# A change to a kernel

A Trainium2 kernel in raw Bass. Each change is traced through the code before it is run; then its result is given, and at the end why.

## The inputs

From the reference program:

~~~python
D_MODEL = 1024
BATCH = 1
SEQ = 256
DEPTH = 1
MIX_WIDTH = D_MODEL
HEAD_DIM = 64
RWKV_WIDTH = MIX_WIDTH // 2
RWKV_HEADS = RWKV_WIDTH // HEAD_DIM
MOBA_WIDTH = MIX_WIDTH - RWKV_WIDTH
MOBA_HEADS = MOBA_WIDTH // HEAD_DIM
DECAY_LORA = 64
ICLR_LORA = 64
GATE_LORA = 128
DECAY_SCALE = math.exp(-0.5)
GN_EPS = 64e-5
MOBA_BLOCK = 256
MOBA_TOPK = 3
MOBA_Q_CHUNK = 32
MEM_LEN = 256
XATTN_HEADS = 4
XATTN_HEAD_DIM = D_MODEL // XATTN_HEADS
D_FF = 4 * D_MODEL
NORM_EPS = 1e-6
RWKV_IN = 3 * RWKV_WIDTH + DECAY_LORA + ICLR_LORA + GATE_LORA
MOBA_IN = 3 * MOBA_WIDTH
IN_WIDTH = RWKV_IN + MOBA_IN
kernel_name = "hymba_rwkv7_moba_xattn_sqrelu"
_drawn_inputs = setup_inputs
def setup_inputs(seed: int = 0) -> dict:
    key = jax.random.key(seed)
    ks = jax.random.split(key, 26)
    L = DEPTH
    f32 = jnp.float32
    nrm = lambda k, shape, s: jax.random.normal(k, shape, f32) * s
    return {
        "x": nrm(ks[0], (BATCH, SEQ, D_MODEL), 1.0),
        "mem": nrm(ks[1], (BATCH, MEM_LEN, D_MODEL), 1.0),
        "norm_mix": 1.0 + nrm(ks[2], (L, D_MODEL), 0.02),
        "w_in": nrm(ks[3], (L, D_MODEL, IN_WIDTH), D_MODEL ** -0.5),
        "rwkv_mu": jax.random.uniform(ks[4], (L, RWKV_IN), f32),
        "rwkv_w0": jax.random.uniform(ks[5], (L, RWKV_WIDTH), f32, -3.0, 1.0),
        "rwkv_w_up": nrm(ks[6], (L, DECAY_LORA, RWKV_WIDTH), 0.1 * DECAY_LORA ** -0.5),
        "rwkv_a0": nrm(ks[7], (L, RWKV_WIDTH), 0.1),
        "rwkv_a_up": nrm(ks[8], (L, ICLR_LORA, RWKV_WIDTH), 0.1 * ICLR_LORA ** -0.5),
        "rwkv_g_up": nrm(ks[9], (L, GATE_LORA, RWKV_WIDTH), GATE_LORA ** -0.5),
        "rwkv_k_k": 0.85 + nrm(ks[10], (L, RWKV_WIDTH), 0.02),
        "rwkv_k_a": 1.0 + nrm(ks[11], (L, RWKV_WIDTH), 0.02),
        "rwkv_r_k": nrm(ks[12], (L, RWKV_HEADS, HEAD_DIM), 0.1),
        "rwkv_ln_w": 1.0 + nrm(ks[13], (L, RWKV_WIDTH), 0.02),
        "rwkv_ln_b": nrm(ks[14], (L, RWKV_WIDTH), 0.01),
        "w_mix_out": nrm(ks[15], (L, MIX_WIDTH, D_MODEL), MIX_WIDTH ** -0.5),
        "norm_xattn": 1.0 + nrm(ks[16], (L, D_MODEL), 0.02),
        "norm_mem": 1.0 + nrm(ks[17], (L, D_MODEL), 0.02),
        "w_xq": nrm(ks[18], (L, D_MODEL, D_MODEL), D_MODEL ** -0.5),
        "w_xkv": nrm(ks[19], (L, D_MODEL, 2 * D_MODEL), D_MODEL ** -0.5),
        "w_xo": nrm(ks[20], (L, D_MODEL, D_MODEL), D_MODEL ** -0.5),
        "norm_ffn": 1.0 + nrm(ks[21], (L, D_MODEL), 0.02),
        "w_ff1": nrm(ks[22], (L, D_MODEL, D_FF), D_MODEL ** -0.5),
        "w_ff2": nrm(ks[23], (L, D_FF, D_MODEL), D_FF ** -0.5),
        "norm_final": 1.0 + nrm(ks[24], (D_MODEL,), 0.02),
    }
def setup_inputs(seed=0):
    import zlib
    import numpy as np
    out = dict(_drawn_inputs(seed))
    spreads = {}
    factors = {'norm_mix': 3.729,
     'rwkv_w_up': 8.0,
     'rwkv_a0': 3.055,
     'rwkv_a_up': 3.557,
     'rwkv_k_k': 200.0,
     'rwkv_k_a': 6.699,
     'rwkv_ln_w': 49.143,
     'rwkv_ln_b': 172.425,
     'norm_xattn': 8.0,
     'norm_mem': 8.0,
     'norm_ffn': 16.98,
     'norm_final': 23.547}
    for name, (base, spread) in spreads.items():
        noise = np.random.default_rng([zlib.crc32(name.encode()), seed]).standard_normal(out[name].shape)
        drawn = base * np.exp(spread * noise) if base else spread * noise
        out[name] = __import__('jax').numpy.asarray(drawn.astype(out[name].dtype))
    for name, factor in factors.items():
        out[name] = (out[name] * factor).astype(out[name].dtype)
    return out
~~~

## The kernel

This version passes the check below. Parts that the changes do not touch are left out, as marked.

~~~python
import math
from contextlib import ExitStack
import concourse.bass as bass
from concourse import mybir
D, T, M = 1024, 256, 256
KT = D // 128
RW, NH, HD = 512, 8, 64
NP = RW // 128
CH, BLK = 32, 16
NCH = T // CH
NG, NU = 4, 16
DECAY = math.exp(-0.5)
GN_EPS, NORM_EPS = 64e-5, 1e-6
XH, XD = 4, 256
NF = 8
# ... lines 16 to 43 left out
OUTS = []
# ... lines 45 to 48 left out
FIRST = {_x[3]: _o for _o, _x in reversed(list(enumerate(OUTS)))}
KIND = {_x[3]: [_o for _o, _y in enumerate(OUTS) if _y[3] == _x[3]] for _x in OUTS}
LAST = {_x[3]: _o for _o, _x in enumerate(OUTS)}
QUARTERS = []
# ... lines 53 to 65 left out
BEGUN, DONE = {}, {}
for _q, (_s, _) in enumerate(QUARTERS):
    BEGUN.setdefault(_s, _q)
    DONE[_s] = _q
ENDS = {DONE[_x[2]]: _o for _o, _x in enumerate(OUTS)}
AFTER = {_q + 1: _o for _q, _o in ENDS.items()}
def nth(o):
    return sum(x[3] == OUTS[o][3] for x in OUTS[:o])
# ... lines 74 to 81 left out
def in_order(do):
# ... lines 83 to 125 left out
    for i, stage in enumerate((do.states_out, do.center, do.deviation, do.normalize, do.gate)):
        stage()
        do.dense(FILL_END[i])
        if i == 1:
            do.pair_turn(NP - 1)
            do.dense(1)
            do.pair_values(NP - 1)
    do.dense(PHASE["mix"] - do.at())
    for j in range(4):
        if j == 3:
            do.rms(2)
        do.dense(FILL_MIX[j])
        do.operand("mix", j)
    for i in range(XH + 1):
        do.dense(FILL_CROSS[i][0])
# ... lines 141 to 144 left out
        do.dense(FILL_CROSS[i][1])
        if i:
            do.weigh(i - 1)
        do.dense(FILL_CROSS[i][2])
        if i >= 2:
            do.values(i - 2)
        do.dense(FILL_CROSS[i][3])
    do.turn(XH - 1)
    do.values(XH - 1)
    do.dense(PHASE["xo"] - do.at())
    do.dense(4)
    do.rms(3)
    for i in range(4):
        do.dense(6)
        do.residual(i)
    do.dense(len(QUARTERS) - do.at())
    do.finish()
PHASE = {_x[3]: 2 * (_x[2] + 1) for _x in OUTS}
class Parts:
    def __init__(self, dense, at, **parts):
        self.dense, self.at = dense, at
# ... lines 166 to 193 left out
def build(nc, io, out):
# ... lines 195 to 197 left out
    with ctx:
        def sb(name, shape, dt=f32):
            return ctx.enter_context(nc.sbuf_tensor(name, shape, dt))
        def sem(name):
            return ctx.enter_context(nc.semaphore(name))
        def flat(x):
            return x.rearrange("p a t -> p (a t)")
        def by_token(x):
            return flat(x).rearrange("p (n c) -> p n c", n=NT)
# ... lines 207 to 214 stand in the diff
        zT = sb("zT", [128, 14, T])
        mqk = sb("mqk", [128, 8, T])
        mval = sb("mval", [128, NT, RW])
        xkey = sb("xkey", [128, KT, M])
# ... lines 219 to 221 left out
        prob, probT = [flat(x[:, :, :])[:, 0:512].rearrange("p (n c) -> p n c", n=NT) for x in (prob2, probT2)]
        small = sb("small", [128, 16])
        s0 = sb("s0", [128, NP, T])
        s1 = sb("s1", [128, NP, T])
        s2 = sb("s2", [128, NP, T])
        s3 = sb("s3", [128, NP, T])
        s4 = sb("s4", [128, NP, T])
# ... lines 229 to 236 left out
        ident = sb("ident", [128, 128])
        ones = sb("ones", [128, 128])
# ... lines 239 to 248 left out
        reset = flat(X[:, :, :])[:, 0:NP * T]
        whole = flat(X[:, :, :])[:, 1024:1024 + 7 * 128].rearrange("p (m c) -> p m c", m=7)
        halves = flat(neu[:, 4, :, :])[:, 0:7 * 2 * CH].rearrange("p (m a t) -> p m a t", m=7, a=2)
        PHI = flat(X[:, :, :])[:, 0:6 * 256].rearrange("p (c h k) -> p c h k", c=6, h=NP)
        powers = [flat(neu[:, i, :, :]).rearrange("p (u t) -> p u t", u=NU) for i in range(5)]
        first_side = neu[:, 0:4, :, :].rearrange("p a j t -> p (a j) t")
        carried = [x[:, :, :].rearrange("p a t -> p (a t)").rearrange("p (u k) -> p u k", u=8) for x in (s3, s4)]
# ... lines 256 to 258 left out
        hwide = AR[:, 2:4, :, :, :].rearrange("p a n b t -> p (a n b t)")
        lora_up = flat(U[:, 0:4, :])
        gate_up = AR[:, 0, :, :, :].rearrange("p n a t -> p (n a t)")
        xqT = zT[:, 0:8, :]
        sq_out = neu[:, :, :, :].rearrange("p a b c -> p (a b c)")[:, 0:D]
# ... lines 264 to 275 stand in the diff
        act_sums, act_root, dve_diag, pe_spread_rms = sem("act_sums"), sem("act_root"), sem("dve_diag"), sem("pe_spread_rms")
        dve_copy, act_rest, act_factor, dve_tails, dve_R = (
            sem(n) for n in ("dve_copy", "act_rest", "act_factor", "dve_tails", "dve_R"))
        params_in, lora_in, gate_in, out_done = sem("params_in"), sem("lora_in"), sem("gate_in"), sem("out_done")
        hi_done, lo_done, dense_mm, out_taken = sem("hi_done"), sem("lo_done"), sem("dense_mm"), sem("out_taken")
        pool_const, pool_link, act_link, dve_link = sem("pool_const"), sem("pool_link"), sem("act_link"), sem("dve_link")
        pe_params, dve_params = sem("pe_params"), sem("dve_params")
# ... lines 283 to 289 stand in the diff
        pe_spread, dve_kk_all, dve_A, dve_B = sem("pe_spread"), sem("dve_kk_all"), sem("dve_A"), sem("dve_B")
        dve_keys, dve_reads = sem("dve_keys"), sem("dve_reads")
        pe_bonus, dve_bonus = sem("pe_bonus"), sem("dve_bonus")
        pe_btok, act_btok, dve_ktok, pe_vtok, act_vtok = sem("pe_btok"), sem("act_btok"), sem("dve_ktok"), sem("pe_vtok"), sem("act_vtok")
        pe_mats, dve_mats, pe_nmat, dve_nmat = sem("pe_mats"), sem("dve_mats"), sem("pe_nmat"), sem("dve_nmat")
# ... lines 295 to 315 left out
        dve_ln_b, gain_in, pe_resid, act_resid = sem("dve_ln_b"), sem("gain_in"), sem("pe_resid"), sem("act_resid")
# ... lines 317 to 321 left out
        def pair(x):
            return x.rearrange("p (a t) -> p a t", a=2)
# ... lines 324 to 335 left out
        def tokens_of(n):
            return slice(128 * n, 128 * n + 128)
# ... lines 338 to 348 left out
        def op_no(what, j):
            return {"x": 0, "mem": 4, "mix": 8, "xo": 12}[what] + j
# ... lines 351 to 354 left out
        def _(sp):
            sp.dma_start(prow[0:8, :], io["norm_mix"].rearrange("l (r p) -> (l r) p", p=128)).then_inc(mix_in, 16)
            x = io["x"].rearrange("b (n p) d -> p (b n) d", p=128)
            first = io["w_in"].rearrange("l (k p) n -> p (l k) n", p=128)
            first_to = raw[:, 0, :].rearrange("p (k c) -> p k c", k=8)
            for half in range(2):
                c, k = slice(512 * half, 512 * half + 512), slice(4 * half, 4 * half + 4)
                sp.dma_start(stage[0][:, :, c], x[:, :, c]).then_inc(x_in[half], 16)
                sp.dma_start(first_to[:, k, :], first[:, k, UNITS[0][3]:UNITS[0][3] + 256]).then_inc(first_in[half], 16)
# ... lines 364 to 381 left out
            for u in range(2, len(UNITS)):
                load_unit(u)
                if u == NRAW - 1:
                    sp.dma_start(stage[1], io["mem"].rearrange("b (n p) d -> p (b n) d", p=128)).then_inc(mem_in, 16)
# ... lines 386 to 396 left out
        def _(pool):
            n = [0]
            def link(ins):
                n[0] += 1
                ins.then_inc(pool_link, 1)
                pool.wait_ge(pool_link, n[0])
# ... lines 403 to 408 left out
            nc.gpsimd.memset(ones[:, :], 1.0 / D).then_inc(pool_const, 1)
# ... lines 410 to 441 left out
            for count, what in enumerate(("mix", "xo")):
                for j in range(4):
                    pool.wait_ge(out_taken, FIRST[what] + j + 1)
# ... lines 445 to 456 left out
        def _(pe):
            mm, turn_op = nc.tensor.matmul, nc.tensor.transpose
            pe.wait_ge(pool_const, 1)
            at = [0]
            def quarter(q):
                s, part = QUARTERS[q]
                what, _, r, _, _ = UNITS[s // 2]
                if q == BEGUN[s]:
                    o = OUT_OF_HALF.get(s, 0)
                    if what != "f2" and s == OUTS[o][1] and o >= 2:
                        pe.wait_ge(out_taken, o - 1)
# ... lines 468 to 471 left out
                wh, wl = view(w_hi), view(w_lo)
# ... lines 473 to 477 left out
                opening = o and o - FIRST[what] <= (what in ("xo", "f1")) and s == OUTS[o][1]
                if what == "mix" and q == BEGUN[s] and s == OUTS[FIRST[what]][1]:
                    pe.wait_ge(dve_mixed, NP)
                b = dense_bank[o % 2]
                if what in ("mv", "xv"):
                    dst = b[:, 256 * part:256 * part + 256]
                    for k in range(4):
                        xk = 4 * (s % 2) + k
                        hi, lo = op_hi[which][:, xk, tokens_of(part)], op_lo[which][:, xk, tokens_of(part)]
                        mm(dst, hi, wh[:, k, :], start=(xk == 0), stop=False)
                        mm(dst, hi, wl[:, k, :], start=False, stop=False)
                        last = mm(dst, lo, wh[:, k, :], start=False, stop=(xk == KT - 1))
                    if q == DONE[s]:
                        last.then_inc(dense_mm, 1)
                    return
                if s < 2:
                    dst, c = first_out[part], slice(128 * part, 128 * part + 128)
                    for k in range(4):
                        xk = 4 * s + k
                        if part == 0 and k % 2 == 0:
                            pe.wait_ge(dve_op, xk // 2 + 1)
                        mm(dst, wh[:, k, c], op_hi[0][:, xk, :], start=(xk == 0), stop=False)
                        mm(dst, wh[:, k, c], op_lo[0][:, xk, :], start=False, stop=False)
                    if part == 0:
                        pe.wait_ge(lo_done, s + 1)
                    for k in range(4):
                        xk = 4 * s + k
                        last = mm(dst, wl[:, k, c], op_hi[0][:, xk, :], start=False, stop=(xk == KT - 1))
# ... lines 506 to 511 stand in the diff
                    if what == "mix" and s == OUTS[FIRST[what]][1] and k in (0, 2):
# ... lines 513 to 520 stand in the diff
                if q == DONE[s]:
                    last.then_inc(dense_mm, 1)
            def down(q, s, n, wh, wl):
                _, _, r, _, j = UNITS[s // 2]
# ... lines 525 to 530 stand in the diff
                    hi, lo = op_hi[1][:, xk, tokens_of(n)], op_lo[1][:, xk, tokens_of(n)]
                    first, final = g == 0 and i == 0 and k == 0, g == NF - 1 and i == 1 and k == 1
                    mm(dst[:, :], hi, wh[:, k, :], start=first, stop=False)
                    mm(dst[:, :], hi, wl[:, k, :], start=False, stop=False)
                    last = mm(dst[:, :], lo, wh[:, k, :], start=False, stop=final)
                if final:
                    last.then_inc(pe_acc, 1)
                elif q == DONE[s]:
                    last.then_inc(dense_mm, 1)
            def dense(n):
                for q in range(at[0], at[0] + n):
                    quarter(q)
                at[0] += n
            bank5 = [None]
            def residual(i):
                n, j = divmod(i, 2)
# ... lines 547 to 556 stand in the diff
                    pe.wait_ge(mix_in, 16)
                    turn_op(B[5][:, 0:8], prow[0:8, :], ident[0:8, 0:8]).then_inc(pe_params, 1)
                else:
                    pe.wait_ge(params_in, 16 * (len(PARAMS) - 1))
                    pe.wait_ge(dve_params, 1)
                    turn_op(B[5][:, 0:NROW], prow[0:NROW, :], ident[0:NROW, 0:NROW]).then_inc(pe_params, 1)
            def load(m, q):
# ... lines 564 to 571 left out
                if m and q >= 2:
                    pe.wait_ge(dve_op, 4 + q - 1)
                for a in range(2):
                    for n in range(NT):
                        last = turn_op(b[:, 256 * a + 128 * n:256 * a + 128 * n + 128],
                                       stage[m][:, n, 256 * q + 128 * a:256 * q + 128 * a + 128], ident[:, :])
                last.then_inc(pe_load, 1)
                if (m, q) == (1, 3):
                    bank5[0] = dve_op, 8
            def spread(m):
# ... lines 582 to 585 left out
                for n in range(NT):
                    last = mm(B[5][:, tokens_of(n)], ones[:, :], diagonal[m][:, n, :], start=True, stop=True)
                last.then_inc(pe_spread_rms, 1)
                bank5[0] = dve_rms, m + 1
            def rms(i):
# ... lines 591 to 593 left out
                if i == 2:
                    for a in range(2):
                        last = mm(B[5][:, 0:T], ones[:, :], square_sum[:, a, :], start=(a == 0), stop=(a == 1))
                    bank5[0] = act_rms, 1
# ... lines 598 to 604 stand in the diff
                pe.wait_ge(lora_in, 32)
                pe.wait_ge(act_gates, 1)
                pe.wait_ge(dve_op, 4)
                pe.wait_ge(dve_copy, 4)
                for lo in (0, 64):
                    for p in range(NP):
                        last = mm(B[lo // 32 + p // 2][:, (p % 2) * T:(p % 2) * T + T],
                                  lora_up[lo:lo + 64, tokens_of(p)], zT[lo:lo + 64, 12, :], start=True, stop=True)
                last.then_inc(pe_lora, 1)
            def head_sums(src, signal):
                for n in range(NT):
                    for p in range(NP):
                        c = NH * n + 2 * p
                        last = mm(B[0][:, c:c + 2], src[:, p, tokens_of(n)], ind[:, :], start=True, stop=True)
                last.then_inc(signal, 1)
            def spread_heads(banks, signal):
                for p in range(NP):
                    for n in range(NT):
                        c = NH * n + 2 * p
                        o = (p % 2) * T + 128 * n
                        last = turn_op(B[banks[p // 2]][:, o:o + 128],
                                       hwide[:, HD * c:HD * c + 128], ident[:, :])
                last.then_inc(signal, 1)
            def by_pair(banks, lhs, rhs, signal):
                for p in range(NP):
                    last = mm(B[banks[p // 2]][:, (p % 2) * T:(p % 2) * T + T], lhs(p), rhs(p), start=True, stop=True)
# ... lines 631 to 686 left out
            def right_side(g, b):
                n, first = g // 2, 4 * (g % 2)
# ... lines 689 to 825 left out
            def pair_scores(p):
                if p == 0:
                    pe.wait_ge(out_taken, FIRST["mq"] + 4)
# ... lines 829 to 843 left out
            def pair_values(p):
                if p == 0:
                    pe.wait_ge(out_taken, FIRST["mv"] + 2)
# ... lines 847 to 853 left out
            def scores(h):
                pe.wait_ge(out_taken, FIRST["xq"] + h + 1)
# ... lines 856 to 874 left out
            def values(h):
# ... lines 876 to 879 left out
                pe.wait_ge(out_taken, KIND["xv"][h] + 1)
# ... lines 881 to 893 left out
        def _(act):
# ... lines 895 to 898 left out
            def link(ins):
                links[0] += 1
                ins.then_inc(act_link, 1)
                act.wait_ge(act_link, links[0])
            def split_hi(s):
# ... lines 904 to 908 left out
                if s >= NSPLIT:
                    act.wait_ge(dense_mm, s - NSPLIT + 1)
                r, view = split_views(s)
                op(view(w_hi), r, ACT.Copy).then_inc(hi_done, 1)
            def quarter(q):
# ... lines 914 to 917 left out
                if q in ENDS and OUTS[ENDS[q]][3] == "f1":
                    take(ENDS[q])
            def follow(o):
                what, j = OUTS[o][3:5]
                if what == "z":
                    act.wait_ge(dve_params, 2)
                    act.wait_ge(out_taken, o + 1)
                    for a in range(2):
                        t = 2 * j + a
                        last = op(zT[:, t, :], tmp[:, 0, a * T:a * T + T], ACT.Copy, scale=onemu[:, t:t + 1])
                    last.then_inc(act_rest, 1)
                if what == "xo":
                    operand(what, j)
                if what == "f1":
                    hidden(o)
            def dense(n):
                for q in range(at[0], at[0] + n):
                    quarter(q)
                at[0] += n
            def operand(what, j):
                act.wait_ge(out_taken, FIRST[what] + j + 1)
                if what == "mix":
                    act.wait_ge(dense_mm, OUTS[LAST["mix"]][2] + 1)
                name = {"mix": "norm_xattn", "xo": "norm_ffn"}[what]
                for a in range(2):
                    last = op(op_hi[0][:, 2 * j + a, :], hT[:, 2 * j + a, :], ACT.Copy, scale=gain(name, 2 * j + a))
# ... lines 944 to 958 stand in the diff
                    act.wait_ge(pe_load, q + 1)
                    if q == 0:
                        act.wait_ge(dve_params, 1)
                else:
                    act.wait_ge(pe_load, n + 1)
                src = pair(load_bank(m, q)[:, :])
                for a in range(2):
                    last = op(op_hi[m][:, 2 * q + a, :], src[:, a, :], ACT.Copy,
# ... lines 967 to 970 left out
            def stats(m):
# ... lines 972 to 977 left out
                for n in range(NT):
                    last = op(sq_out, stage[m][:, n, :], ACT.Square, accum_out=row_sum[:, 2 * m + n:2 * m + n + 1])
                    if n == 0:
                        link(last)
# ... lines 982 to 985 left out
            def rms(i):
# ... lines 987 to 990 left out
                act.wait_ge(out_taken, FIRST["mix"] + 4)
                op(rinv[:, 0, :], B[5][:, 0:T], ACT.Sqrt, bias=eps[:, 0:1]).then_inc(act_rms, 1)
# ... lines 993 to 1022 left out
            def tokens():
                act.wait_ge(pe_btok, 1)
                op(btok[:, 0, :], B[0][:, :], ACT.Copy)
                op(btok[:, 1, :], B[1][:, :], ACT.Copy).then_inc(act_btok, 1)
            def bonus():
# ... lines 1028 to 1030 left out
                op(vtok[:, 1, :], B[2][:, :], ACT.Copy).then_inc(act_vtok, 1)
            def right_side(g, b):
                act.wait_ge(pe_right, g + 1)
                op(U[:, 4 * g:4 * g + 4, :], quad(B[b][:, :]), ACT.Copy).then_inc(act_right, 1)
            def square(i):
                if i == 0:
                    act.wait_ge(pe_square2, 1)
                    op(powers[2], by_unit(B[2][:, :]), ACT.Copy).then_inc(act_square2, 1)
                else:
                    right_side(0, 0)
            def fourth(i):
                if i < 2:
                    act.wait_ge(pe_fourth, i + 1)
                    op(powers[i], by_unit(B[1 + i][:, :]), ACT.Copy).then_inc(act_fourth, 1)
                if i == 1:
                    right_side(1, 0)
            def eighth(i):
                if i == 0:
                    act.wait_ge(pe_eighth, 1)
                    op(powers[2], by_unit(B[1][:, :]), ACT.Copy).then_inc(act_eighth, 1)
                right_side(2 + i, (3, 0)[i])
            def solve():
                for g in range(NG):
                    act.wait_ge(pe_solve, g + 1)
                    op(first_side[:, 4 * g:4 * g + 4, :], quad(B[g][:, :]), ACT.Copy).then_inc(act_solve, 1)
            def carry():
                for g in range(NG):
                    act.wait_ge(pe_carry, g + 1)
                    op(carried[g // 2][:, 4 * (g % 2):4 * (g % 2) + 4, :], quad(B[g][:, :]), ACT.Copy).then_inc(act_carry, 1)
            def outq(n):
# ... lines 1061 to 1063 left out
                for c in range(4):
                    if c >= 2:
                        act.wait_ge(dve_q, c - 1)
                    op(s0[:, :, :].rearrange("p a (n c t) -> p n a c t", n=NT, c=4)[:, :, :, c, :], by_side(B[c][:, 0:256]),
                       ACT.Copy).then_inc(act_out, 1)
# ... lines 1069 to 1077 left out
            def deviation():
                act.wait_ge(dve_center, 1)
                op(s1[:, :, :], s0[:, :, :], ACT.Square).then_inc(act_dev, 1)
                act.wait_ge(pe_var, 1)
                op(hsum[:, :], B[0][:, 0:NT * NH], ACT.Sqrt, scale=1.0 / HD, bias=eps[:, 1:2]).then_inc(act_std, 1)
            def gate():
                for b in range(2):
                    act.wait_ge(dve_gate, b + 1)
                    op(op_hi[0][:, 2 * b:2 * b + 2, :], s0[:, 2 * b:2 * b + 2, :], ACT.Copy).then_inc(act_gate, 1)
# ... lines 1087 to 1094 left out
            def pair_turn(p):
                for e in range(2):
                    act.wait_ge(pe_pairT, 2 * p + e + 1)
                    op(probT2[:, e, :], B[4 + e][:, 0:384], ACT.Copy).then_inc(act_pairT, 1)
            def pair_values(p):
                act.wait_ge(pe_mixed, p + 1)
                op(op_hi[0][:, 4 + p, :], B[4][:, 0:T], ACT.Copy).then_inc(act_mixed, 1)
# ... lines 1102 to 1107 left out
            def turn(h):
                act.wait_ge(pe_turn, h + 1)
                op(flat(probT[:, :, :]), B[5][:, :], ACT.Copy).then_inc(act_turn, 1)
            def values(h):
                act.wait_ge(pe_values, h + 1)
                op(op_hi[1][:, 2 * h:2 * h + 2, :], pair(B[4][:, :]), ACT.Copy).then_inc(act_values, 1)
# ... lines 1114 to 1120 stand in the diff
                    if i:
                        act.wait_ge(act_hsum, i)
                    op(sq_out[:, 0:512], h_tok[:, n, 512 * j:512 * j + 512], ACT.Square,
                       accum_out=sq_sum[:, i:i + 1]).then_inc(act_hsum, 1)
# ... lines 1125 to 1133 left out
                    op(out_half, out_half, ACT.Copy, scale=root[:, n:n + 1]).then_inc(act_final, 1)
            in_order(Parts(dense, lambda: at[0], load=load, stats=stats, rms=rms, gates=gates, rates=rates, operand=operand,
# ... lines 1136 to 1141 left out
        def _(dve):
            tt, ts, stt, cp = (nc.vector.tensor_tensor, nc.vector.tensor_scalar,
# ... lines 1144 to 1146 left out
            def link(ins):
                links[0] += 1
                ins.then_inc(dve_link, 1)
                dve.wait_ge(dve_link, links[0])
            def split_lo(s):
                dve.wait_ge(hi_done, s + 1)
                r, view = split_views(s)
                tt(view(w_lo), r, view(w_hi).bitcast(f32), ALU.subtract).then_inc(lo_done, 1)
# ... lines 1155 to 1170 left out
            def dense(n):
                for q in range(at[0], at[0] + n):
                    quarter(q)
                at[0] += n
            def take(o, what, j):
                dve.wait_ge(dense_mm, OUTS[o][2] + 1)
                src = pair(dense_bank[o % 2][:, :])
                if what in ("mix", "xo"):
# ... lines 1179 to 1182 left out
                    dve.wait_ge(out_taken, o)
                    tt(h, src, h, ALU.add).then_inc(out_taken, 1)
# ... lines 1185 to 1188 left out
                if what in ("mv", "xv"):
# ... lines 1190 to 1193 left out
                    last.then_inc(out_taken, 1)
                    return
                if what in ("z", "xk", "xv"):
                    dve.wait_ge(dve_rms, 2 if what in ("xk", "xv") else 1)
                if o == FIRST["xq"]:
                    dve.wait_ge(dve_rms, 3)
                    dve.wait_ge(act_mixed, NP)
                dst = {"mq": mqk, "xk": xkey, "xq": xqT}.get(what)
                dst = pair(tmp[:, 0, :]) if dst is None else dst[:, 2 * j:2 * j + 2, :]
                r = 1 if what in ("xk", "xv") else 0
                if o == 0:
                    tt(dst[:, 0, :], first_out[0], rinv[:, 0, :], ALU.mult)
                    tt(dst[:, 1, :], first_out[1], rinv[:, 0, :], ALU.mult).then_inc(out_taken, 1)
                    return
                tt(dst, src, rinv[:, r:r + 1, :].to_broadcast([128, 2, T]), ALU.mult).then_inc(out_taken, 1)
            def shift(n, j):
                dve.wait_ge(act_rest, n + 1)
                for a in range(2):
                    t = 2 * j + a
                    last = stt(out=zT[:, t, 1:T], in0=tmp[:, 0, a * T:a * T + T - 1], scalar=gain("rwkv_mu", t),
                               in1=zT[:, t, 1:T], op0=ALU.mult, op1=ALU.add)
                last.then_inc(dve_shift, 1)
            def operand(what, j):
                dve.wait_ge(act_op, op_no(what, j) + 1)
                name = {"mix": "norm_xattn", "xo": "norm_ffn"}[what]
                for a in range(2):
                    k = 2 * j + a
                    last = stt(out=op_lo[0][:, k, :], in0=hT[:, k, :], scalar=gain(name, k),
# ... lines 1222 to 1230 stand in the diff
                   ALU.subtract).then_inc(dve_hidden, 1)
            def params(part):
                dve.wait_ge(pe_params, part + 1)
                if part == 0:
                    cp(par[:, 0:8], B[5][:, 0:8]).then_inc(dve_params, 1)
                    return
                link(cp(par[:, 8:NROW], B[5][:, 8:NROW]))
                r = ROW["rwkv_mu"][0]
                ts(onemu[:, :], par[:, r:r + 14], -1.0, 1.0, ALU.mult, ALU.add)
                r = ROW["rwkv_k_a"][0]
                ts(one_k_a[:, :], par[:, r:r + NP], -1.0, 1.0, ALU.mult, ALU.add).then_inc(dve_params, 1)
                dve.wait_ge(dve_params, 2)
            def load(m, q):
# ... lines 1244 to 1248 left out
                src = pair(load_bank(m, q)[:, :])
                for a in range(2):
                    k = 2 * q + a
                    last = stt(out=op_lo[m][:, k, :], in0=src[:, a, :], scalar=gain(("norm_mix", "norm_mem")[m], k),
                               in1=op_hi[m][:, k, :].bitcast(f32), op0=ALU.mult, op1=ALU.subtract)
                last.then_inc(dve_op, 1)
                if m == 0 and q % 2:
                    split_lo(q // 2)
            def copies(half):
                for q in (2 * half, 2 * half + 1):
                    dve.wait_ge(pe_load, q + 1)
                    cp(hT[:, 2 * q:2 * q + 2, :], pair(B[q][:, :])).then_inc(dve_copy, 1)
            def diagonal_of(m):
                dve.wait_ge(act_root, m + 1)
                r = row_sum[:, 2 * m:2 * m + 2]
                link(nc.vector.reciprocal(r, r))
                for n in range(NT):
                    last = ts(diagonal[m][:, n, :], ident[:, :], row_sum[:, 2 * m + n:2 * m + n + 1], float(D), ALU.mult, ALU.mult)
                last.then_inc(dve_diag, 1)
            def spread_copy(m):
                dve.wait_ge(pe_spread_rms, m + 1)
                cp(rinv[:, m, :], B[5][:, 0:T]).then_inc(dve_rms, 1)
# ... lines 1271 to 1277 stand in the diff
                nc.vector.reciprocal(rinv[:, 0, :], rinv[:, 0, :]).then_inc(dve_rms, 1)
            def sums():
                dve.wait_ge(act_lora, 1)
                dve.wait_ge(pool_const, 2)
                link(nc.vector.tensor_tensor_scan(out=flat(s1[:, :, :]), data0=reset, data1=flat(s0[:, :, :]),
                                                  initial=0.0, op0=ALU.mult, op1=ALU.add))
                tt(s0[:, :, :], s1[:, :, :], s0[:, :, :], ALU.subtract).then_inc(dve_sums, 1)
            def widen(signal):
                link(nc.vector.reciprocal(hsum[:, :], hsum[:, :]))
                cp(hwide.rearrange("p (h k) -> p h k", k=HD),
                   hsum[:, :].unsqueeze(2).to_broadcast([128, NT * NH, HD])).then_inc(signal, 1)
            def key_norm():
                dve.wait_ge(pe_kk, 1)
                ts(hsum[:, :], B[0][:, 0:NT * NH], 1e-24, None, ALU.max).then_inc(dve_kk, 1)
                dve.wait_ge(act_kkroot, 1)
                widen(dve_kkinv)
            def keys(step):
                kz, kk, rate, p_inv = flat(zT[:, 4:8, :]), flat(s4[:, :, :]), flat(s3[:, :, :]), flat(s1[:, :, :])
                q = lambda x: x[:, :, :].rearrange("p a (n t) -> p (a n) t", n=NT)
                if step == 0:
                    dve.wait_ge(pe_spread, 1)
                    for p in range(NP):
                        last = stt(out=s4[:, p, :], in0=zT[:, 4 + p, :], scalar=gain("rwkv_k_k", p),
                                   in1=B[1 + p // 2][:, (p % 2) * T:(p % 2) * T + T], op0=ALU.mult, op1=ALU.mult)
                    last.then_inc(dve_kk_all, 1)
                if step == 1:
# ... lines 1304 to 1306 left out
                    stt(out=AR[:, :, :, 0, :].rearrange("p a n t -> p (a n) t"), in0=q(s4), scalar=-1.0,
                        in1=q(s0), op0=ALU.mult, op1=ALU.mult).then_inc(dve_A, 1)
                if step == 2:
                    dve.wait_ge(act_factor, 1)
                    link(tt(rate, kk, rate, ALU.mult))
                    tt(rate, rate, p_inv, ALU.mult).then_inc(dve_B, 1)
                if step == 3:
                    dve.wait_ge(dve_B, 1)
                    link(tt(kz, flat(s0[:, :, :]), kz, ALU.mult))
                    tt(kk, kz, p_inv, ALU.mult).then_inc(dve_keys, 1)
            def reads():
# ... lines 1318 to 1325 left out
                tt(chunks(s1), chunks(s4), at_end, ALU.mult).then_inc(dve_tails, 1)
# ... lines 1327 to 1365 left out
            def fourth(i):
                if i == 2:
                    dve.wait_ge(pe_fourth, 3)
                    tt(powers[4], by_unit(B[3][:, :]), powers[4], ALU.add).then_inc(dve_fourth, 1)
            def eighth(i):
                if i == 1:
                    dve.wait_ge(pe_eighth, 2)
                    tt(powers[4], by_unit(B[2][:, :]), powers[4], ALU.add).then_inc(dve_eighth, 1)
            def inverse():
                dve.wait_ge(pe_inverse, 1)
                tt(powers[4], by_unit(B[1][:, :]), powers[4], ALU.add).then_inc(dve_inverse, 1)
# ... lines 1377 to 1381 left out
            def outq(n):
# ... lines 1383 to 1385 left out
                for c in (2, 3, 0, 1):
                    if c < 2:
                        dve.wait_ge(act_out, c + 1)
                    tt(s1[:, :, :].rearrange("p a (n c t) -> p n a c t", n=NT, c=4)[:, :, :, c, :],
                       by_side(B[c][:, 256:512]), AR[:, :, :, 1, CH * c:CH * c + CH].rearrange("p a n t -> p n a t"),
                       ALU.add).then_inc(dve_q, 1)
            def phi(half):
                if half == 0:
                    for p in range(NP):
                        ts(s2[:, p, :], s2[:, p, :], gain("rwkv_ln_b", p), None, ALU.add).then_inc(dve_ln_b, 1)
            def from_bank(b):
                return B[b][:, 0:256].rearrange("p (h v) -> p h v", h=NP)
            def psi(c):
# ... lines 1399 to 1406 left out
                else:
                    tt(s4[:, :, 0:HD], from_bank(3 - c % 2), s4[:, :, 0:HD], ALU.add).then_inc(dve_psi, 1)
            def state(c):
                dve.wait_ge(dve_psi, c + 1)
                dve.wait_ge(pe_state, c)
                tt(states[:, c, :, :], from_bank(c % 2), s4[:, :, 0:HD], ALU.add).then_inc(dve_state, 1)
# ... lines 1413 to 1428 left out
            def normalize():
# ... lines 1430 to 1435 left out
                tt(s0[:, :, :], s0[:, :, :], s2[:, :, :], ALU.add).then_inc(dve_norm, 1)
            def gate():
                dve.wait_ge(dve_norm, 1)
                dve.wait_ge(pe_gate, 1)
                for b in range(2):
                    y = s0[:, 2 * b:2 * b + 2, :]
                    tt(y, pair(B[(0, 3)[b]][:, :]), y, ALU.mult).then_inc(dve_gate, 1)
                for b in range(2):
                    dve.wait_ge(act_gate, b + 1)
                    tt(op_lo[0][:, 2 * b:2 * b + 2, :], s0[:, 2 * b:2 * b + 2, :],
                       op_hi[0][:, 2 * b:2 * b + 2, :].bitcast(f32), ALU.subtract).then_inc(dve_gate, 1)
# ... lines 1447 to 1465 left out
            def pair_values(p):
                dve.wait_ge(act_mixed, p + 1)
                tt(op_lo[0][:, 4 + p, :], B[4][:, 0:T], op_hi[0][:, 4 + p, :].bitcast(f32), ALU.subtract).then_inc(dve_mixed, 1)
# ... lines 1469 to 1481 left out
            def values(h):
                dve.wait_ge(act_values, h + 1)
                k = slice(2 * h, 2 * h + 2)
                tt(op_lo[1][:, k, :], pair(B[4][:, :]), op_hi[1][:, k, :].bitcast(f32), ALU.subtract).then_inc(dve_values, 1)
            def finish():
                dve.wait_ge(dve_rms, 4)
                dve.wait_ge(act_resid, 4)
                dve.wait_ge(gain_in, 16)
                for i, (n, j) in enumerate(((0, 0), (1, 0), (0, 1), (1, 1))):
# ... lines 1491 to 1496 left out
                    tt(ostage[:, n, c], h, gain_out[:, c], ALU.mult).then_inc(dve_hgain, 1)
                    if j == 0:
                        dve.wait_ge(act_hsum, i + 1)
                        ts(first_sum[:, n:n + 1], sq_sum[:, i:i + 1], 1.0 / D, NORM_EPS, ALU.mult, ALU.add).then_inc(dve_hsum, 1)
# ... lines 1501 to 1505 left out
                    ts(ostage[:, n, c], ostage[:, n, c], root[:, n:n + 1], None, ALU.mult).then_inc(dve_final, 1)
# ... lines 1507 to 1516 left out
def kernel(**inputs):
# ... lines 1518 to 1522 left out
    for name in INPUTS:
        a = np.ascontiguousarray(inputs[name])
        arrays[f"in_{name}"] = a
        io[name] = nc.dram_tensor(f"in_{name}", a.shape, mybir.dt.from_np(a.dtype), kind="ExternalInput").ap()
# ... lines 1527 to 1529 left out
~~~

## The check

Each version is built for the chip and then run in the instruction-level simulator with its race detector on. The run must end, and the outputs must be finite and agree with the reference within bounds. A version can fail by a data race, a semaphore race, a deadlock, NaN or inf, wrong values, a read of memory that it has not written, or a refusal by the build. The simulator fills memory that was never written with NaN and refuses most reads of bytes that still belong to an earlier tile. The race detector takes semaphore waits and drains, with what follows from them, as order. Queue order serves between TensorE's matmuls and transposes, except in the row-tile case below; on another engine it does not order a compute instruction's write after an earlier compute instruction's read, whatever the distance. It also counts as data races, when nothing orders them, two engines on one PSUM bank and 32-partition quadrant, reads included; two matmuls from different row tiles of one tiling mode into one bank and quadrant; and two Pool instructions in which different Q7 cores both read or both write the same 16 partitions, the cores being counted from each operand's start partition. A wait on an engine's compute instruction covers its earlier compute instructions. Most reads of SBUF or PSUM bytes last written under another tensor's name are refused, padding included.

## Change 1, to the kernel above

~~~diff
--- before.py
+++ after.py
@@ -207,8 +207,8 @@
         raw = sb("raw", [128, NRAW, 8 * 256])
         w_hi = sb("w_hi", [128, NSPLIT, 1024], f32r)
         w_lo = sb("w_lo", [128, NSPLIT, 1024], f32r)
-        op_hi = [sb(f"op{i}_hi", [128, KT, T], f32r) for i in range(2)]
-        op_lo = [sb(f"op{i}_lo", [128, KT, T], f32r) for i in range(2)]
+        op = [sb(f"op{i}", [128, 2, KT, T], f32r) for i in range(2)]
+        op_hi, op_lo = [x[:, 0, :, :] for x in op], [x[:, 1, :, :] for x in op]
         hT = sb("hT", [128, KT, T])
         rinv = sb("rinv", [128, 2, T])
         tmp = sb("tmp", [128, 2, 512])
@@ -264,12 +264,14 @@
         diagonal = [x.rearrange("p (n c) -> p n c", n=NT) for x in (prob[:, 1, :], probT[:, 0, :])]
         square, square_sum = s1[:, 0:2, :], s2[:, 0:2, :]
         h_tok, ostage = xval, by_token(xkey[:, :, :])
+        hid_part = flat(s4[:, :, :]).rearrange("p (n c) -> p n c", n=2)
         gain_out, hid_sq = flat(s0[:, :, :]), flat(s3[:, :, :]).rearrange("p (n c) -> p n c", n=2)
         fin = sb("fin", [128, 10])
         r_sq, sq_sum, first_sum, root = fin[:, 0:2], fin[:, 2:6], fin[:, 6:8], fin[:, 8:10]
         bank = [ctx.enter_context(nc.psum_tensor(f"bank{i}", [128, 512], f32)) for i in range(8)]
         B, dense_bank = bank[0:6], bank[6:8]
         first_out = [dense_bank[0][:, 0:T], B[4][:, 0:T]]
+        hidden_bank = bank[4:8]
         out_acc = [[bank[2 * n + j] for j in range(2)] for n in range(NT)]
         raw_in, first_in = [sem(f"raw_in{i}") for i in range(NRAW)], [sem(f"first_in{i}") for i in range(2)]
         x_in, mem_in, mix_in = [sem("x_in0"), sem("x_in1")], sem("mem_in"), sem("mix_in")
@@ -283,7 +285,8 @@
         pe_load, act_op, dve_op = sem("pe_load"), sem("act_op"), sem("dve_op")
         pe_square, pool_square = sem("pe_square"), sem("pool_square")
         act_rms, dve_rms = sem("act_rms"), sem("dve_rms")
-        act_hidden, dve_hidden = sem("act_hidden"), sem("dve_hidden")
+        act_hidden, dve_hidden, act_part, dve_square = (
+            sem(n) for n in ("act_hidden", "dve_hidden", "act_part", "dve_square"))
         dve_shift, act_gates, pe_lora, act_lora = sem("dve_shift"), sem("act_gates"), sem("pe_lora"), sem("act_lora")
         dve_sums, act_exp = sem("dve_sums"), sem("act_exp")
         act_kk, pe_kk, dve_kk, act_kkroot, dve_kkinv = sem("act_kk"), sem("pe_kk"), sem("dve_kk"), sem("act_kkroot"), sem("dve_kkinv")
@@ -506,6 +509,20 @@
                     if q == DONE[s]:
                         last.then_inc(dense_mm, 1)
                     return
+                if what == "f1":
+                    b = hidden_bank[2 * (nth(o) % 2) + s % 2]
+                    for k in range(4 * part, 4 * part + 4):
+                        first, final = q == BEGUN[s] and k % 4 == 0, q == DONE[s] and k % 4 == 3
+                        if opening and k % 2 == 0:
+                            pe.wait_ge(dve_op, op_no("xo", k // 2) + 1)
+                        if first:
+                            mm(pair(b[:, :]), wh[:, k, :], op[0][:, :, k, :], start=True, stop=False)
+                        mm(b[:, 0:T], wl[:, k, :], op_hi[0][:, k, :], start=False, stop=False)
+                        if not first:
+                            last = mm(pair(b[:, :]), wh[:, k, :], op[0][:, :, k, :], start=False, stop=final)
+                    if q == DONE[s]:
+                        last.then_inc(dense_mm, 1)
+                    return
                 dst = b[:, (s % 2) * T:(s % 2) * T + T]
                 for k in range(4 * part, 4 * part + 4):
                     first, final = q == BEGUN[s] and k % 4 == 0, q == DONE[s] and k % 4 == 3
@@ -513,8 +530,8 @@
                         pe.wait_ge(dve_gate, 3 + k // 2)
                     if opening and what == "xo" and k % 2 == 0:
                         pe.wait_ge(dve_values, k // 2 + 1)
-                    if opening and what in ("z", "xk", "xq", "f1") and k % 2 == 0:
-                        pe.wait_ge(dve_op, op_no({"z": "x", "xk": "mem", "xq": "mix", "f1": "xo"}[what], k // 2) + 1)
+                    if opening and what in ("z", "xk", "xq") and k % 2 == 0:
+                        pe.wait_ge(dve_op, op_no({"z": "x", "xk": "mem", "xq": "mix"}[what], k // 2) + 1)
                     mm(dst, wh[:, k, :], op_hi[which][:, k, :], start=first, stop=False)
                     mm(dst, wh[:, k, :], op_lo[which][:, k, :], start=False, stop=False)
                     last = mm(dst, wl[:, k, :], op_hi[which][:, k, :], start=False, stop=final)
@@ -525,6 +542,7 @@
                 g, i = r // 4, s % 2
                 if i == 0 and q == BEGUN[s]:
                     pe.wait_ge(dve_hidden, 2 * g + 2)
+                    pe.wait_ge(act_resid, 4)
                 dst = out_acc[n][j // 2]
                 for k in range(2):
                     xk = 4 * (g % 2) + 2 * i + k
@@ -547,10 +565,8 @@
                 if i == 0:
                     pe.wait_ge(out_taken, LAST["xo"] + 1)
                     pe.wait_ge(dve_rms, 4)
-                if i >= 2:
-                    pe.wait_ge(act_resid, i - 1)
                 for a in range(4):
-                    last = turn_op(B[4 + j][:, 128 * a:128 * a + 128], hT[:, 4 * j + a, tokens_of(n)], ident[:, :])
+                    last = turn_op(bank[i][:, 128 * a:128 * a + 128], hT[:, 4 * j + a, tokens_of(n)], ident[:, :])
                 last.then_inc(pe_resid, 1)
             def params(part):
                 if part == 0:
@@ -598,7 +614,7 @@
                 else:
                     for n in range(NT):
                         for a in range(2):
-                            last = mm(B[5][:, n:n + 1], square_sum[:, a, tokens_of(n)], ones[:, 0:1],
+                            last = mm(B[3][:, n:n + 1], square_sum[:, a, tokens_of(n)], ones[:, 0:1],
                                       start=(a == 0), stop=(a == 1))
                 last.then_inc(pe_square, 1)
             def lora():
@@ -944,15 +960,17 @@
                 last.then_inc(act_op, 1)
             def hidden(o):
                 n = nth(o)
-                act.wait_ge(out_taken, o + 1)
                 k = 4 * (n // 2 % 2) + 2 * (n % 2)
-                op(op_hi[1][:, k:k + 2, :], pair(tmp[:, n % 2, :]), ACT.Square).then_inc(act_hidden, 1)
+                act.wait_ge(dve_square, n + 1)
+                op(op_hi[1][:, k:k + 2, :], pair(hid_sq[:, n % 2, :]), ACT.Copy).then_inc(act_hidden, 1)
             def take(o):
                 n = nth(o)
-                act.wait_ge(dense_mm, OUTS[o][2] + 1)
                 if n >= 2:
-                    act.wait_ge(dve_hidden, n - 1)
-                op(tmp[:, n % 2, :], dense_bank[o % 2][:, :], ACT.Relu).then_inc(out_taken, 1)
+                    act.wait_ge(dve_square, n - 1)
+                for i in range(2):
+                    act.wait_ge(dense_mm, OUTS[o][1 + i] + 1)
+                    op(hid_part[:, n % 2, i * T:i * T + T], hidden_bank[2 * (n % 2) + i][:, T:2 * T],
+                       ACT.Copy).then_inc(act_part, 1)
             def load(m, q):
                 n = 4 * m + q
                 if m == 0:
@@ -1114,7 +1132,7 @@
             def residual(i):
                 n, j = divmod(i, 2)
                 act.wait_ge(pe_resid, i + 1)
-                op(h_tok[:, n, 512 * j:512 * j + 512], B[4 + j][:, :], ACT.Copy).then_inc(act_resid, 1)
+                op(h_tok[:, n, 512 * j:512 * j + 512], bank[i][:, :], ACT.Copy).then_inc(act_resid, 1)
             def finish():
                 for i, (n, j) in enumerate(((0, 0), (1, 0), (0, 1), (1, 1))):
                     act.wait_ge(dve_h, i + 1)
@@ -1222,9 +1240,16 @@
                                in1=op_hi[0][:, k, :].bitcast(f32), op0=ALU.mult, op1=ALU.subtract)
                 last.then_inc(dve_op, 1)
             def hidden(n):
+                x, sq = tmp[:, n % 2, :], hid_sq[:, n % 2, :]
+                if n >= 2:
+                    dve.wait_ge(act_hidden, n - 1)
+                for i in range(2):
+                    dve.wait_ge(act_part, 2 * n + i + 1)
+                    c = slice(i * T, i * T + T)
+                    last = tt(x[:, c], hidden_bank[2 * (n % 2) + i][:, 0:T], hid_part[:, n % 2, c], ALU.add)
+                last.then_inc(out_taken, 1)
                 dve.wait_ge(out_taken, FIRST["f1"] + n + 1)
-                sq = hid_sq[:, n % 2, :]
-                link(tt(sq, tmp[:, n % 2, :], tmp[:, n % 2, :], ALU.mult))
+                stt(out=sq, in0=x, scalar=0.0, in1=x, op0=ALU.max, op1=ALU.mult).then_inc(dve_square, 1)
                 dve.wait_ge(act_hidden, n + 1)
                 k = 4 * (n // 2 % 2) + 2 * (n % 2)
                 tt(op_lo[1][:, k:k + 2, :], pair(sq), op_hi[1][:, k:k + 2, :].bitcast(f32),
@@ -1271,7 +1296,7 @@
             def rms(i):
                 if i == 3:
                     dve.wait_ge(pe_square, 2)
-                    link(ts(r_sq, B[5][:, 0:2], NORM_EPS, None, ALU.add))
+                    link(ts(r_sq, B[3][:, 0:2], NORM_EPS, None, ALU.add))
                     nc.vector.reciprocal(r_sq, r_sq).then_inc(dve_rms, 1)
                     return
                 dve.wait_ge(act_rms, i - 1)
~~~

### Trace

1. The diff, in order.
 - `op0`/`op1` become [128,2,KT,T]; `op_hi`/`op_lo` are slices of them.
 - `hid_part` is a view of s4, and `hidden_bank` is banks 4 to 7.
 - New semaphores: `act_part`, `dve_square`.
 - The f1 matmul gets its own branch, with a 512-column moving operand.
 - `down` gains `pe.wait_ge(act_resid, 4)`.
 - PE `residual` writes `bank[i]` (0 to 3) and drops its i>=2 wait; ACT reads `bank[i]`.
 - `rms(3)` moves from B[5] to B[3].
 - ACT `take`/`hidden` and DVE `hidden` are rebuilt around `act_part`, `dve_square` and `out_taken`.

2. Operand layout. `op[0][:, :, k, :]` is partition, 2 steps of KT*T = 2048, then 256: 512 f32r columns. `pair(b[:, :])` is 2x256 fp32, one 2 KiB bank. The Trainium skill's limit is 512 columns in one bank, so it is legal. The total space is unchanged: two tensors per operand become one of double size.

3. Does the start flag spoil the accumulation? At the first k the pair matmul has start=True and writes all 512 columns. Then `wl` adds into columns 0:256. Later k do `wl` first, then the pair matmul. Within a half, no second start hits that bank, and each half has its own bank: `2 * (nth(o) % 2) + s % 2`. Columns 0:T hold wh·hi + wl·hi and T:2T hold wh·lo; their sum matches the old three products.

4. Bank reuse. n=0 uses banks 4,5; n=1 uses 6,7; n=2 uses 4,5 again. At its first half PE waits `out_taken, o - 1`, which means o-2 is taken. For n=2 that is n=0, whose increment now follows both DVE adds. For n=1, o-2 is the last xo output, so both dense banks are clear.

5. Do ACT and DVE collide on a bank? ACT reads columns T:2T after `dense_mm` and increments `act_part`; DVE waits `act_part, 2 * n + i + 1` before reading 0:T of the same bank. For n=0, i=0 the value is 1; for i=1, 2; for n=15 the last is 32. While ACT reads the first half's bank, PE writes the neighbouring bank. No overlap.

6. SBUF reuse on the hidden path. ACT overwrites `hid_part[n % 2]` after `dve_square` n-1, which follows the DVE adds of n-2. DVE rewrites `tmp[n % 2]` after a wait on its own adds of n-1 (`dve.wait_ge(out_taken, ...)`), and that wait covers the stt of n-2. The `link` around sq has gone; was it the order against the older `tt(op_lo...)` read of sq? The `out_taken` wait just before the stt stands on a later DVE instruction and covers that read, and `act_hidden` n-1 covers ACT's read. The stt gives max(x,0)*x, the squared ReLU.

7. `out_taken` for f1 now rises from DVE only, as the other outputs do. The DVE wait sees FIRST+n+1 after its own increment. This closes too.

8. `rms(3)` in B[3]: DVE reads it, links, and raises `dve_rms` to 4. PE `residual(0)` waits `dve_rms, 4`, before `residual(3)` can write bank 3.

9. Now the new wait in `down`: `pe.wait_ge(act_resid, 4)` at each f2 half's first quarter with i == 0. ACT raises `act_resid` once per residual, after `pe_resid`. So the fourth increment needs PE to have issued `residual(3)`. Where does PE issue it? `in_order` is not changed: after xo's phase come `do.dense(4)`, `do.rms(3)`, then four times `do.dense(6)` and `do.residual(i)`. The residuals stand after 10, 16, 22 and 28 quarters. Does any f2 quarter stand among those 28?

10. UNITS and QUARTERS are left out, so the position has to come from printed lines.
 - An f1 output has two halves (`OUTS[o][1 + i]`, i = 0, 1) of two quarters each: 4 quarters.
 - A `down` half covers two k-tiles and two token parts: 2 quarters.
 - Group g waits `dve_hidden, 2 * g + 2`, so g=0 needs f1 outputs 0 and 1.
 - Group 0 reads `xk = 4 * (g % 2) + 2 * i + k`, tiles 0 to 3 of op1.
 - f1 output n=4 writes `k = 4 * (n // 2 % 2) + 2 * (n % 2)` = 0, so tiles 0,1 again.

11. What orders that overwrite after f2 group 0's reads? ACT's `hidden(4)` waits `dve_square` 5, which descends from `take(4)`'s `dense_mm` count for output 4's halves. No printed line waits for f2 separately. Before the change it was likewise `dense_mm, OUTS[o][2] + 1`. The version that passes therefore needs group 0's halves with i == 0 to come before output 4's last half.

12. Count the latest possible placement. Up to output 4's end stand f1 outputs 0 to 4 (20 quarters) and group 0's f2 halves: two column blocks times two halves, 8 quarters. That is 28 quarters, and f2's first lies at 20 at the latest in unit order. The natural order, four f1 outputs and then group 0, puts it at 16. Either place precedes `residual(3)` at 28.

13. Run it with f2 first at quarter 16. PE has issued residuals 0 and 1, so ACT raises `act_resid` to 2. The third `dense(6)` reaches `down`, which waits for 4. `residual(2)` and `residual(3)` are behind it in PE's own queue. At 20, `residual(2)` and `residual(3)` are behind it as well. No other engine increments `act_resid`, so PE never moves and the others run dry.

14. Was the wait needed? Banks 0 to 3 are both residual targets and `out_acc`, so it does order those two uses. Its value, however, cannot be met from that place in the stream.

15. Weighing. The data path, banks and space close. The wait of step 9 blocks PE on work later in its own stream, on every schedule. The only reservation is that the quarter order is unseen and is inferred from op1's reuse. The forecast is a deadlock at the first f2 half.

Verdict before the run: it deadlocks (chance of passing: 22 in 100).

### Result

The version deadlocked.

~~~text
DeadlockException: Deadlock detected!
simulate(): machine quiescent with 36 timeline(s) still parked — deadlock:
  core 0 I-189: parked on SemWait { wait: SyncWait { sync_type: semaphore, id: 122, ant_name: Some("hi_done"), wait_mode: sem_ge_imm, wait_value: Some(78), wait_reg: None }, receive_overhead_ns: 0 }
  core 0 I-4118: parked on SemWait { wait: SyncWait { sync_type: semaphore, id: 233, ant_name: Some("act_resid"), wait_mode: sem_ge_imm, wait_value: Some(4), wait_reg: None }, receive_overhead_ns: 29 }
  core 0 I-5574: parked on SemWait { wait: SyncWait { sync_type: semaphore, id: 124, ant_name: Some("dense_mm"), wait_mode: sem_ge_imm, wait_value: Some(75), wait_reg: None }, receive_overhead_ns: 8 }
  core 0 I-6559: parked on SemWait { wait: SyncWait { sync_type: semaphore, id: 122, ant_name
~~~

## Trying a fix

Step 13 found it: the `act_resid` wait for 4 is PE's in `down`. `residual(2)` and `residual(3)` stand behind it. The waits on `dense_mm` 75 and `hi_done` 78 are likely starved split work; the message is cut. Repair: issue all residuals before f2, since both write banks 0 to 3.

~~~diff
--- before.py
+++ after.py
@@ -156,5 +156,5 @@
     do.rms(3)
     for i in range(4):
-        do.dense(6)
+        do.dense(2)
         do.residual(i)
     do.dense(len(QUARTERS) - do.at())
~~~

The residuals now stand after 6, 8, 10 and 12 quarters, ahead of f2 at the likely quarter 16, so `act_resid` can reach 4 and bank ownership passes once. All positions stay even, between halves. The remaining risk is a left-out split or hidden stage that makes ACT or DVE wait past those points, or a race or a wrong value in the new f1 path that the deadlock hid. Chance of passing: 77 in 100.

The patched version passed the check.

The run confirms that the moved residuals let `act_resid` reach 4 before f2 needs it, and that the deadlock hid no second fault that the check finds. The version was not run on a chip. The patch cures the fault: the new wait, the four hidden banks and the merged operands stay. It gives up the wider spacing of the residuals among the dense quarters. Tying the parked waits on `dense_mm` and `hi_done` to split work was a guess: `split_hi` and `split_lo` hold such waits, but the message names no engine and the value of `NSPLIT` is left out.

## Why change 1 failed

The rule, from the code: a queue cannot wait for a semaphore whose increment depends on a later instruction of that queue. In the kernel before the change `dense(6)` was harmless, because residuals used `B[4 + j]`, apart from `out_acc` in banks 0 to 3, and `down` had no such wait. A chip would hang too: the Trainium skill's page on hangs lists unsatisfiable semaphore waits as a cause.

The trace in hindsight. The forecast was right, and steps 9 and 13 reached the real cause. Step 12 is wrong to keep 20 open as a place for f2's first quarter ("Either place"): by step 11, group 0's halves with i == 0 must come before output 4's last half, so at most 18 f1 quarters precede the first of them, and 16 if units are whole. Both are below 28, so the finding holds. Step 13's quarter 16 rested on the left-out `UNITS` and `QUARTERS`; the parked `dense_mm` wait for 75 supports it, since 66 earlier halves, counted from the shapes, plus 8 f1 halves make 74. The patched version's pass also shows that f2 does not start before quarter 12. Because that version keeps the merged operands, the four hidden banks and the move to B[3], its pass also shows that the simulator finds no fault in what steps 2 to 8 closed.

To carry over. When a change adds a wait to one engine's stream, find where that same stream issues the work that leads to the awaited increment, and count that it comes earlier, including in unchanged scheduling code such as `in_order`.
